# A change to a kernel

A Trainium2 kernel in Tile for eight cores. Each change is traced through the code before it is run; then its result is given, and at the end why.

## The inputs

From the reference program:

~~~python
D_MODEL = 2048
BATCH = 1
SEQ = 512
DEPTH = 1
GRID_W = 64
ROPE_THETA = 10000.0
Q_BLOCK = 128
EPS = 1e-6
HEAD_DIM = 128
HA = 8
HKV = 2
G_A = HA // HKV
HB = 8
QK_NOPE = 128
QK_ROPE = 64
V_DIM = 128
KV_RANK = 512
QK_B = QK_NOPE + QK_ROPE
W_QA = HA * HEAD_DIM
W_KA = HKV * HEAD_DIM
W_VA = HKV * HEAD_DIM
W_QB = HB * QK_B
W_CKV = KV_RANK
W_KPE = QK_ROPE
W_IN = W_QA + W_KA + W_VA + W_QB + W_CKV + W_KPE
MIX_A = HA * HEAD_DIM
MIX_B = HB * V_DIM
MIX_W = MIX_A + MIX_B
D_FF = 4 * D_MODEL
N_MOD = 6
kernel_name = "hybrid_gqa_mla_axialrope_block"
_drawn_inputs = setup_float32
def setup_float32(seed: int = 0) -> dict:
    key = jax.random.key(0)
    ks = jax.random.split(key, 20)
    f = jnp.float32
    def w(k, shape, fan_in):
        return jax.random.normal(k, shape, f) * (fan_in ** -0.5)
    def gain(k, shape):
        return 1.0 + 0.05 * jax.random.normal(k, shape, f)
    L = DEPTH
    return {
        "x": jax.random.normal(ks[0], (BATCH, SEQ, D_MODEL), f),
        "c": jax.random.normal(ks[1], (BATCH, D_MODEL), f),
        "w_ada": w(ks[2], (L, D_MODEL, N_MOD * D_MODEL), D_MODEL),
        "b_ada": 0.02 * jax.random.normal(ks[3], (L, N_MOD * D_MODEL), f),
        "g_pre_attn": gain(ks[4], (L, D_MODEL)),
        "w_in": w(ks[5], (L, D_MODEL, W_IN), D_MODEL),
        "g_q_a": gain(ks[6], (L, HEAD_DIM)),
        "g_k_a": gain(ks[7], (L, HEAD_DIM)),
        "g_ckv": gain(ks[8], (L, KV_RANK)),
        "w_kv_b": w(ks[9], (L, KV_RANK, HB * (QK_NOPE + V_DIM)), KV_RANK),
        "g_out_a": gain(ks[10], (L, MIX_A)),
        "g_out_b": gain(ks[11], (L, MIX_B)),
        "w_out": w(ks[12], (L, MIX_W, D_MODEL), MIX_W),
        "g_post_attn": gain(ks[13], (L, D_MODEL)),
        "g_pre_mlp": gain(ks[14], (L, D_MODEL)),
        "w_mlp_in": w(ks[15], (L, D_MODEL, D_FF), D_MODEL),
        "w_mlp_out": w(ks[16], (L, D_FF, D_MODEL), D_FF),
        "g_post_mlp": gain(ks[17], (L, D_MODEL)),
    }
def setup_float32(seed=0):
    import zlib
    import numpy as np
    out = dict(_drawn_inputs(seed))
    spreads = {}
    factors = {'g_pre_attn': 7.518,
     'g_q_a': 8.0,
     'g_k_a': 8.0,
     'g_ckv': 3.505,
     'g_out_a': 3.224,
     'g_out_b': 3.352}
    for name, (base, spread) in spreads.items():
        noise = np.random.default_rng([zlib.crc32(name.encode()), seed]).standard_normal(out[name].shape)
        drawn = base * np.exp(spread * noise) if base else spread * noise
        out[name] = __import__('jax').numpy.asarray(drawn.astype(out[name].dtype))
    for name, factor in factors.items():
        out[name] = (out[name] * factor).astype(out[name].dtype)
    return out
def setup_inputs():
    return {k: jnp.asarray(v).astype(jnp.bfloat16) for k, v in setup_float32(0).items()}
~~~

## The kernel

This version passes the check below.

~~~python
import numpy as np
import ml_dtypes
import concourse.bass as bass
from concourse import mybir
BF = mybir.dt.bfloat16
F32 = mybir.dt.float32
ALU = mybir.AluOpType
ACT = mybir.ActivationFunctionType
AX = mybir.AxisListType
RG = [list(range(8))]
ALL = ("core_a", "core_b", "hbm")
EPS = 1e-6
def input_shard_spec():
    return {
        "w_kv_b": (None, None, ALL),
        "w_mlp_in": (None, None, ALL),
        "w_mlp_out": (None, ALL, None),
    }
def _rope_np(dim):
    t = np.arange(512)
    row, col = (t // 64).astype(np.float32), (t % 64).astype(np.float32)
    half = dim // 2
    inv = np.float32(10000.0) ** (-np.arange(0, half, 2, dtype=np.float32) / np.float32(half))
    ar, ac = row[:, None] * inv, col[:, None] * inv
    ang = np.concatenate([ar, ar, ac, ac], axis=-1).astype(np.float32)
    def lay(a):
        return a.reshape(4, 128, dim).transpose(1, 0, 2).reshape(128, 4 * dim)
    return lay(np.cos(ang)).astype(np.float32), lay(np.sin(ang)).astype(np.float32)
def kernel(tc, ins, outs):
    nc = tc.nc
    V, S, G, T = nc.vector, nc.scalar, nc.gpsimd, nc.tensor
    out = outs[0]
    def gate(later, *earlier, sync=True):
        kind = mybir.DependencyClass.Sync if sync else mybir.DependencyClass.NoSync
        for e in earlier:
            tc.add_manual_dep(later.ins, e.ins.name, mybir.DependencyInfo(kind, mybir.DependencyReason.DATA), reason="pace")
    p = np.arange(128)
    ident = np.eye(128, dtype=np.float32)
    selY = np.zeros((128, 2, 32), np.float32)
    for t in range(2):
        for i in range(16):
            selY[np.arange(8) * 16 + i, t, t * 16 + i] = 1
    selX = np.zeros((8, 128, 2, 32), np.float32)
    for k in range(8):
        for t in range(2):
            for i in range(16):
                selX[k, 16 * k + i, t, 16 * t + i] = 1
    cb = np.concatenate([ident, selY.reshape(128, -1)], 1).astype(ml_dtypes.bfloat16)
    hh = (p[:, None] % 32 == p[None, :] % 32).astype(np.float32)
    cosA, sinA = _rope_np(128)
    cosB, sinB = _rope_np(64)
    cf = np.concatenate([np.full((128, 1), 1 / 16, np.float32), hh], 1).astype(np.float32)
    ctab = np.concatenate([cosA, sinA, cosB, sinB], 1).astype(np.float32)
    d_cb = nc.inline_tensor(cb, name="c_bf")
    d_cf = nc.inline_tensor(cf, name="c_f32")
    d_tab = nc.inline_tensor(ctab, name="c_tab")
    d_sx = nc.inline_tensor(selX.reshape(1024, 64).astype(ml_dtypes.bfloat16), name="c_selx")
    pid = nc.sync.partition_id()
    pidg = nc.gpsimd.partition_id()
    import contextlib
    es = contextlib.ExitStack()
    with es:
        sb = es.enter_context(tc.sbuf_pool(name="sb", bufs=1))
        ovp = es.enter_context(tc.sbuf_pool(name="ov", bufs=1))
        psp = es.enter_context(tc.psum_pool(name="ps", bufs=1))
        K = 1024
        def ov(shape, dt, name, kb):
            return ovp.tile(shape, dt, name=name, tag=name, offset=int(kb * K))
        def st(shape, dt=BF, name=None, tag=None, bufs=1):
            return sb.tile(shape, dt, name=name, tag=tag or name, bufs=bufs)
        def ps(name, shape, dt=F32, tag="acc"):
            return psp.tile(shape, dt, name=name, tag=tag, bufs={"acc": 4, "tp": 2, "sm": 2}[tag])
        def xchg(pairs, stream, **kw):
            with tc.collective(replica_groups=RG, shared_outs=[o[:] for o, _ in pairs], sems=len(pairs), stream=stream) as cc:
                incs = [cc.remote_dma_broadcast_einops(o[:], i, remote_sem=s, **kw) for (o, i), s in zip(pairs, cc.sems)]
                trig = list(cc.triggers)
                for (o, _), s, n in zip(pairs, cc.sems, incs):
                    cc.wait_inc(s, n, acquire=[o[:]])
            return trig
        nc.scalar.preload_act_table_set("natural_log_exp_and_others")
        ET = mybir.EngineType
        es.enter_context(tc.manual_schedule(engines={ET.PE, ET.Activation, ET.DVE, ET.Pool}))
        DS = nc.sync.dma_start
        ct = st([128, 16], BF, "ct")
        DS(out=ct[:], in_=ins["c"][0, :].rearrange("(p j) -> p j", j=16))
        consb = st([128, 192], BF, "consb")
        DS(out=consb[:, 0:128], in_=d_cb[:, 0:128])
        x = ov([128, 4, 2048], BF, "x", 0)
        xin = ins["x"][0].rearrange("(t p) d -> p t d", p=128)
        DS(out=x[:, 0, :], in_=xin[:, 0, :])
        consf = st([128, 129], F32, "consf")
        wa = ins["w_ada"][0].rearrange("(p j) n -> p j n", j=16)
        ada1 = [ov([128, 4, 512], BF, f"ada1_{k}", 64 + 4 * k) for k in range(4)]
        bsl = st([128, 6], BF, "bsl")
        ba = ins["b_ada"][0]
        for k in range(4):
            DS(out=ada1[k][:, :, 0:256], in_=wa[:, 4 * k:4 * k + 4, bass.ds(pid * 256, 256)])
            DS(out=ada1[k][:, :, 256:512], in_=wa[:, 4 * k:4 * k + 4, bass.ds(pid * 256 + 2048, 256)])
            if k == 0:
                DS(out=consf[:, 0:1], in_=d_cf[:, 0:1])
                DS(out=bsl[:, 0:2], in_=ba[bass.ds(pid * 256, 256)].rearrange("(j p) -> p j", p=128))
                DS(out=bsl[:, 2:4], in_=ba[bass.ds(pid * 256 + 2048, 256)].rearrange("(j p) -> p j", p=128))
                DS(out=bsl[:, 4:6], in_=ins["g_pre_attn"][0, bass.ds(pid * 256, 256)].rearrange("(j p) -> p j", p=128))
        for t in range(1, 4):
            DS(out=x[:, t, :], in_=xin[:, t, :])
        eps = st([128, 1], F32, "eps")
        V.memset(eps[:], EPS)
        ones = st([128, 128], BF, "ones")
        V.memset(ones[:], 1.0)
        identb = consb[:, 0:128]
        selYb = consb[:, 128:192].rearrange("p (t m) -> p t m", t=2)
        hhf = consf[:, 1:129]
        s16 = consf[:, 0:1]
        def rstd(o, ss, n, w):
            tmp = st([128, w], F32, "rstdtmp%d" % w, bufs=2)
            S.activation(tmp[:], ss, ACT.Ln, bias=eps[:, 0:1], scale=1.0 / n)
            S.activation(o, tmp[:], ACT.Exp, scale=-0.5)
        ca = st([128, 16], F32, "ca")
        ce = st([128, 16], F32, "ce")
        V.tensor_scalar(ce[:], ct[:], -1.0, 80.0, ALU.mult, ALU.min)
        S.activation(ce[:], ce[:], ACT.Exp)
        V.tensor_scalar(ce[:], ce[:], 1.0, None, ALU.add)
        V.reciprocal(ce[:], ce[:])
        V.tensor_tensor(ca[:], ce[:], ct[:], ALU.mult)
        chi = st([128, 16], BF, "chi")
        clo = st([128, 16], BF, "clo")
        V.tensor_copy(chi[:], ca[:])
        V.tensor_tensor(clo[:], ca[:], chi[:], ALU.subtract)
        crep = st([128, 16, 32], BF, "crep")
        V.tensor_copy(crep[:, :, 0:16], chi[:].unsqueeze(2).broadcast_to([128, 16, 16]))
        V.tensor_copy(crep[:, :, 16:32], clo[:].unsqueeze(2).broadcast_to([128, 16, 16]))
        def matvec(tiles, name):
            acc = ps("mv_" + name, [128, 512], tag="sm")
            for k in range(4):
                for q in range(4):
                    T.matmul(acc[32 * q:32 * q + 32, :], lhsT=crep[:, 4 * k + q, :], rhs=tiles[k][:, q, :],
                             start=(k == 0), stop=(k == 3))
            rows = ov([128, 512], F32, "mvrows" + name, 36 if name == "a" else 29)
            V.tensor_copy(rows[:], acc[:])
            return rows
        n_ev = [0]
        def evac(o, i, scale=None, e=None):
            n_ev[0] += 1
            if e == "S" or (e is None and n_ev[0] % 2):
                if scale is None:
                    return S.copy(o, i)
                return S.activation(o, i, ACT.Copy, scale=scale)
            if scale is None:
                return V.tensor_copy(o, i)
            return V.tensor_scalar(o, i, scale, None, ALU.mult)
        xT = ov([128, 16, 512], BF, "xT", 16)
        ssx = st([128, 4], F32, "ssx")
        rx = st([128, 4], F32, "rx")
        junkx = ov([128, 2048], BF, "junkx", 32)
        junk = st([128, 512], BF, "junk")
        def xsq(t):
            S.activation(junkx[:], x[:, t, :], ACT.Square, accum_out=ssx[:, t:t + 1])
        def xtr(t, gs, e):
            for g in gs:
                tp = ps("xtp", [128, 4, 128], BF, tag="acc")
                for c in range(4):
                    T.transpose(tp[:, c, :], x[:, t, (4 * g + c) * 128:(4 * g + c + 1) * 128], identb)
                evac(xT[:, 4 * g:4 * g + 4, 128 * t:128 * t + 128], tp[:], e=e[g % len(e)])
        xsq(0)
        xtr(0, range(4), "V")
        rows = matvec(ada1, "a")
        mps = ps("mps", [128, 4], tag="sm")
        for k in range(4):
            mpsw = T.matmul(mps[:, k:k + 1], lhsT=rows[:, 128 * k:128 * k + 128], rhs=s16, start=True, stop=True)
        modp = st([128, 4], F32, "modp")
        V.tensor_tensor(modp[:], mps[:], bsl[:, 0:4], ALU.add)
        modw = V.scalar_tensor_tensor(modp[:, 2:4], modp[:, 2:4], 1.0, bsl[:, 4:6], ALU.add, ALU.mult)
        modall = st([128, 8, 4], F32, "modall")
        xchg([(modall, modp[:])], None, repeat="R p f -> S p R f")
        xsq(1)
        xtr(1, range(4), "SV")
        xtr(2, range(4), "SV")
        xtr(3, range(4), "SV")
        shbf = st([128, 16], BF, "shbf")
        V.tensor_copy(shbf[:].rearrange("p (r j) -> p r j", j=2), modall[:, :, 0:2])
        shrep = [shbf[:, c:c + 1].broadcast_to([128, 128]) for c in range(16)]
        W = ov([128, 16, 520], BF, "W", 96)
        wi = ins["w_in"][0].rearrange("(c p) n -> p c n", p=128)
        for k in range(2):
            cs = slice(8 * k, 8 * k + 8)
            for d in (DS(out=W[:, cs, 0:64], in_=wi[:, cs, bass.ds(pid * 64 + 1024, 64)]),
                      DS(out=W[:, cs, 64:128], in_=wi[:, cs, bass.ds(pid * 64 + 3072, 64)]),
                      DS(out=W[:, cs, 128:136], in_=wi[:, cs, bass.ds(pid * 8 + 3584, 8)])):
                gate(d, mpsw)
        gqk = st([128, 2, 128], BF, "gqk")
        DS(out=gqk[:, 0, :], in_=ins["g_q_a"][0, :].partition_broadcast(128))
        DS(out=gqk[:, 1, :], in_=ins["g_k_a"][0, :].partition_broadcast(128))
        selX_ = st([128, 2, 32], BF, "selX")
        DS(out=selX_[:].rearrange("p a b -> p (a b)"), in_=d_sx[bass.ds(pid * 128, 128), :])
        tab = ov([128, 1536], F32, "tab", 112.5)
        DS(out=tab[:], in_=d_tab[:, :])
        DS(out=W[:, :, 136:264], in_=wi[:, :, bass.ds(pid * 128, 128)])
        DS(out=W[:, :, 264:520], in_=wi[:, :, bass.ds(pid * 192 + 1536, 256)])
        gcol = st([128, 2], BF, "gcol")
        DS(out=gcol[:, 0:1], in_=ins["g_out_a"][0, bass.ds(pid * 128, 128)].unsqueeze(1))
        DS(out=gcol[:, 1:2], in_=ins["g_out_b"][0, bass.ds(pid * 128, 128)].unsqueeze(1))
        gckv = st([128, 4], BF, "gckv")
        DS(out=gckv[:], in_=ins["g_ckv"][0].rearrange("(j p) -> p j", p=128))
        gcolf = st([128, 2], F32, "gcolf")
        gckvf = st([128, 4], F32, "gckvf")
        for c in range(16):
            evac(xT[:, c, :], xT[:, c, :], modall[:, c // 2, 2 + c % 2:3 + c % 2], e="V")
        xsq(2)
        xsq(3)
        rstd(rx[:], ssx[:], 2048, 4)
        t_cA = tab[:, 0:512].rearrange("p (t d) -> p t d", t=4)
        t_sA = tab[:, 512:1024].rearrange("p (t d) -> p t d", t=4)
        t_cB = tab[:, 1024:1280].rearrange("p (t d) -> p t d", t=4)
        t_sB = tab[:, 1280:1536].rearrange("p (t d) -> p t d", t=4)
        gtab = [ov([128, 4, 128], F32, f"gtab{k}", 118.5 + 2 * k) for k in range(4)]
        for k in range(2):
            gb = gqk[:, k, :].unsqueeze(1).broadcast_to([128, 4, 128])
            V.tensor_tensor(gtab[2 * k][:], t_cA, gb, ALU.mult)
            V.tensor_tensor(gtab[2 * k + 1][:], t_sA, gb, ALU.mult)
        psS = [ps(f"psS{t}", [128, 136]) for t in range(4)]
        bps = ps("bps", [128, 136], tag="sm")
        for c in range(16):
            T.matmul(bps[:], lhsT=shrep[c], rhs=W[:, c, 0:136], start=(c == 0), stop=(c == 15))
            for t in range(4):
                T.matmul(psS[t][:], lhsT=xT[:, c, 128 * t:128 * t + 128], rhs=W[:, c, 0:136], start=(c == 0), stop=(c == 15))
        bias = st([128, 456], F32, "bias")
        S.copy(bias[:, 0:136], bps[:])
        kvs = st([128, 4, 136], BF, "kvs")
        for t in range(4):
            kvw = V.scalar_tensor_tensor(kvs[:, t, :], psS[t][:], rx[:, t:t + 1], bias[:, 0:136], ALU.mult, ALU.add)
        kvg = ov([128, 8, 4, 136], BF, "kvg", 134.5)
        kvtrig = xchg([(kvg, kvs[:])], None, repeat="R p t f -> S p R t f")
        def proj(c0, c1, nm, tag):
            bp = ps("b" + nm, [128, c1 - c0], tag="sm")
            for c in range(16):
                T.matmul(bp[:], lhsT=shrep[c], rhs=W[:, c, c0:c1], start=(c == 0), stop=(c == 15))
            S.copy(bias[:, c0:c1], bp[:])
            def run(t):
                acc = ps("p" + nm, [128, c1 - c0], tag=tag)
                for c in range(16):
                    T.matmul(acc[:], lhsT=xT[:, c, 128 * t:128 * t + 128], rhs=W[:, c, c0:c1], start=(c == 0), stop=(c == 15))
                return acc
            return run
        big = []
        def bulk(first=None, **kw):
            d = DS(**kw)
            if first is not None:
                gate(d, first)
            if len(big) >= 3:
                gate(d, big[-3])
            big.append(d)
            return d
        wkv = st([128, 4, 256], BF, "wkv")
        bulk(first=kvtrig[0], out=wkv[:], in_=ins["w_kv_b"][0].rearrange("(c p) n -> p c n", p=128))
        wo = ov([128, 2, 2048], BF, "wo", 126.5)
        for h in range(2):
            bulk(first=kvtrig[0], out=wo[:, h, :], in_=ins["w_out"][0, bass.ds(pid * 128 + 1024 * h, 128), :])
        ada2 = []
        for gcp in range(2):
            tiles = [ov([128, 4, 512], BF, f"ada2_{gcp}_{k}", 64 + 16 * gcp + 4 * k) for k in range(4)]
            for k in range(4):
                for mm in range(2):
                    off = 2048 * (2 + 2 * gcp + mm)
                    bulk(out=tiles[k][:, :, 256 * mm:256 * mm + 256], in_=wa[:, 4 * k:4 * k + 4, bass.ds(pid * 256 + off, 256)])
            ada2.append(tiles)
        bcol = st([128, 4, 2], BF, "bcol")
        gcol3 = st([128, 3, 2], BF, "gcol3")
        for k, m in enumerate((2, 3, 4, 5)):
            gate(DS(out=bcol[:, k, :], in_=ba[bass.ds(pid * 256 + 2048 * m, 256)].rearrange("(j p) -> p j", p=128)), big[-4])
        for k, nm in enumerate(("g_post_attn", "g_pre_mlp", "g_post_mlp")):
            gate(DS(out=gcol3[:, k, :], in_=ins[nm][0, bass.ds(pid * 256, 256)].rearrange("(j p) -> p j", p=128)), big[-4])
        gate(DS(out=consb[:, 128:192], in_=d_cb[:, 128:192]), big[-4])
        gate(DS(out=consf[:, 1:129], in_=d_cf[:, 1:129]), big[-4])
        W1 = [ov([128, 8, 1024], BF, "W1a", 32), ov([128, 8, 1024], BF, "W1b", 48)]
        w1in = ins["w_mlp_in"][0].rearrange("(c p) n -> p c n", p=128)
        for c in range(8):
            bulk(out=W1[c // 4][:, 2 * (c % 4):2 * (c % 4) + 2, :], in_=w1in[:, 2 * c:2 * c + 2, :])
        def rope(o, src, ctab_, stab_, D, E, nm):
            a = st([128, 4, D], F32, "ropeA%d" % D, bufs=1)
            b = st([128, 4, D], F32, "ropeB%d" % D, bufs=1)
            E.tensor_tensor(a[:], src, ctab_, ALU.mult)
            E.tensor_tensor(b[:], src, stab_, ALU.mult)
            f = D // 4
            av = a[:].rearrange("p t (h w f) -> p (t h) w f", w=2, f=f)
            bv = b[:].rearrange("p t (h w f) -> p (t h) w f", w=2, f=f)
            oview = o.rearrange("p t (h w f) -> p (t h) w f", w=2, f=f)
            E.tensor_tensor(oview[:, :, 0, :], av[:, :, 0, :], bv[:, :, 1, :], ALU.subtract)
            E.tensor_tensor(oview[:, :, 1, :], av[:, :, 1, :], bv[:, :, 0, :], ALU.add)
        def tpose4(dst, src, D, e):
            tp = ps("tp4", [128, 512], BF, tag="tp")
            for t in range(4):
                T.transpose(tp[0:D, 128 * t:128 * t + 128], src(t), identb)
            evac(dst, tp[0:D, :], e=e)
        qaf = ov([128, 4, 128], F32, "qaf", 144)
        qproj = proj(136, 264, "qa", "acc")
        for t in range(4):
            acc = qproj(t)
            V.scalar_tensor_tensor(qaf[:, t, :], acc[:], rx[:, t:t + 1], bias[:, 136:264], ALU.mult, ALU.add)
        xown = st([128, 2, 512], BF, "xown")
        def xownf(hf, e):
            gp = ps("xo", [128, 512], tag="sm")
            for t in range(2):
                for q in range(4):
                    T.matmul(gp[32 * q:32 * q + 32, :], lhsT=selX_[:, t, :], rhs=x[:, 2 * hf + t, 512 * q:512 * q + 512], start=(t == 0), stop=(t == 1))
            evac(xown[:, hf, :], gp[:], e=e)
        ssq = st([128, 4], F32, "ssq")
        rq = st([128, 4], F32, "rq")
        for t in range(4):
            S.activation(junk[:, 0:128], qaf[:, t, :], ACT.Square, accum_out=ssq[:, t:t + 1])
        rstd(rq[:], ssq[:], 128, 4)
        scA = st([128, 4], F32, "scA")
        nscA = st([128, 4], F32, "nscA")
        S.activation(scA[:], rq[:], ACT.Copy, scale=128 ** -0.5)
        S.activation(nscA[:], rq[:], ACT.Copy, scale=-(128 ** -0.5))
        qar = st([128, 4, 128], BF, "qar")
        rope(qar[:], qaf[:], gtab[0][:], gtab[1][:], 128, V, "qa")
        qn = st([128, 4, 128], BF, "qn")
        qpf = ov([128, 4, 64], F32, "qpf", 146)
        qprojb = proj(264, 456, "qb", "sm")
        def qbp(t):
            acc = qprojb(t)
            V.scalar_tensor_tensor(qn[:, t, :], acc[:, 0:128], rx[:, t:t + 1], bias[:, 264:392], ALU.mult, ALU.add)
            V.scalar_tensor_tensor(qpf[:, t, :], acc[:, 128:192], rx[:, t:t + 1], bias[:, 392:456], ALU.mult, ALU.add)
        qbp(0)
        ckT = ov([128, 4, 512], BF, "ckT", 151)
        def ckt(c, e):
            tp = ps("tpc", [128, 512], BF, tag="tp")
            for t in range(4):
                for o in range(2):
                    T.transpose(tp[64 * o:64 * o + 64, 128 * t:128 * t + 128], kvg[:, 2 * c + o, t, 64:128], identb)
            evac(ckT[:, c, :], tp[:], gckvf[:, c:c + 1], e=e)
        ssc = st([128, 4], F32, "ssc")
        rc = st([128, 4], F32, "rc")
        def sscf(t):
            S.activation(junk[:, 0:512].rearrange("p (r c) -> p r c", r=8), kvg[:, :, t, 64:128], ACT.Square, accum_out=ssc[:, t:t + 1])
        grp = (pidg // 4) * 2
        kaf = ov([128, 4, 128], F32, "kaf", 149)
        va = st([128, 4, 128], BF, "va")
        kpf = st([128, 4, 64], F32, "kpf")
        G.tensor_copy(kaf[:].rearrange("p t (r c) -> p r t c", r=2), kvg[:, bass.ds(grp, 2), :, 0:64])
        G.tensor_copy(kpf[:].rearrange("p t (r c) -> p r t c", r=8), kvg[:, :, :, 128:136])
        G.tensor_copy(va[:].rearrange("p t (r c) -> p r t c", r=2), kvg[:, bass.ds(grp + 4, 2), :, 0:64])
        G.tensor_copy(gckvf[:], gckv[:])
        kpr = st([128, 4, 64], BF, "kpr")
        rope(kpr[:], kpf[:], t_cB, t_sB, 64, G, "kp")
        ssk = st([128, 4], F32, "ssk")
        rk = st([128, 4], F32, "rk")
        for t in range(4):
            S.activation(junk[:, 0:128], kaf[:, t, :], ACT.Square, accum_out=ssk[:, t:t + 1])
        rstd(rk[:], ssk[:], 128, 4)
        for t in range(4):
            S.activation(kaf[:, t, :], kaf[:, t, :], ACT.Copy, scale=rk[:, t:t + 1])
        kar = st([128, 4, 128], BF, "kar")
        ckt(0, "V")
        ckt(1, "S")
        qbp(1)
        ckt(2, "V")
        ckt(3, "S")
        rope(kar[:], kaf[:], gtab[2][:], gtab[3][:], 128, V, "ka")
        qaT = st([128, 512], BF, "qaT")
        kaT = st([128, 512], BF, "kaT")
        tpose4(qaT[:], lambda t: qar[:, t, :], 128, "V")
        xownf(0, "S")
        xownf(1, "S")
        for t in range(4):
            sscf(t)
        rstd(rc[:], ssc[:], 512, 4)
        tpose4(kaT[:], lambda t: kar[:, t, :], 128, "V")
        G.tensor_copy(gcolf[:], gcol[:])
        kvb = st([128, 4, 256], BF, "kvb")
        def kvmm(t, e):
            acc = ps("kvps", [128, 256], tag="sm")
            for c in range(4):
                T.matmul(acc[:], lhsT=ckT[:, c, 128 * t:128 * t + 128], rhs=wkv[:, c, :], start=(c == 0), stop=(c == 3))
            evac(kvb[:, t, :], acc[:], rc[:, t:t + 1], e=e)
        kpT = st([64, 512], BF, "kpT")
        knT = st([128, 512], BF, "knT")
        qnT = st([128, 512], BF, "qnT")
        qpT = st([64, 512], BF, "qpT")
        qpr = st([128, 4, 64], BF, "qpr")
        grows = ov([128, 4, 512], BF, "grows", 96)
        msend = st([128, 4, 2], F32, "msend")
        mgat = st([128, 8, 4, 2], F32, "mgat")
        mgb = st([128, 8, 4, 2], BF, "mgb")
        def gates_col(gcp, rows):
            mp = ps("mp", [128, 4], tag="tp")
            for k in range(4):
                T.matmul(mp[:, k:k + 1], lhsT=rows[:, 128 * k:128 * k + 128], rhs=s16, start=True, stop=True)
            V.tensor_tensor(msend[:, 2 * gcp:2 * gcp + 2, :].rearrange("p a b -> p (a b)"), mp[:], bcol[:, 2 * gcp:2 * gcp + 2, :].rearrange("p a b -> p (a b)"), ALU.add)
        def gates_send():
            V.tensor_tensor(msend[:, 0, :], msend[:, 0, :], gcol3[:, 0, :], ALU.mult)
            V.scalar_tensor_tensor(msend[:, 2, :], msend[:, 2, :], 1.0, gcol3[:, 1, :], ALU.add, ALU.mult)
            V.tensor_tensor(msend[:, 3, :], msend[:, 3, :], gcol3[:, 2, :], ALU.mult)
            xchg([(mgat, msend[:])], None, repeat="R p a b -> S p R a b")
        def gates_bc(m):
            if m == 0:
                V.tensor_copy(mgb[:], mgat[:])
            gp = ps("gp", [128, 512], tag="sm")
            for j in range(4):
                for q in range(4):
                    T.matmul(gp[32 * q:32 * q + 32, 128 * j:128 * j + 128], lhsT=mgb[:, 2 * q + j // 2, m, j % 2:j % 2 + 1].broadcast_to([128, 32]),
                             rhs=identb, start=True, stop=True)
            evac(grows[:, m, :], gp[:])
        scB = 192 ** -0.5
        rls = st([128, 2, 4], F32, "rls")
        Ps, PTs, oTs, zrs = {}, {}, {}, {}
        def score(u):
            h, t = u // 4, u % 4
            qs = slice(128 * t, 128 * t + 128)
            s_ps = ps("s_ps", [128, 512])
            if h == 0:
                T.matmul(s_ps[:], lhsT=qaT[:, qs], rhs=kaT[:], start=True, stop=True)
            else:
                T.matmul(s_ps[:], lhsT=qnT[:, qs], rhs=knT[:], start=True, stop=False)
                T.matmul(s_ps[:], lhsT=qpT[:, qs], rhs=kpT[:], start=False, stop=True)
            mx = st([128, 1], F32, "mx", bufs=4)
            V.reduce_max(mx[:], s_ps[:], axis=AX.X)
            nm = st([128, 1], F32, "nm", bufs=4)
            V.tensor_scalar(nm[:], mx[:], nscA[:, t:t + 1] if h == 0 else -scB, None, ALU.mult)
            P = st([128, 512], BF, "P", bufs=4)
            ls = st([128, 1], F32, "ls", bufs=8)
            S.activation(P[:], s_ps[:], ACT.Exp, bias=nm[:, 0:1], scale=scA[:, t:t + 1] if h == 0 else scB, accum_out=ls[:, 0:1])
            Ps[u] = (P, ls)
        def trans(u, e):
            h, t = u // 4, u % 4
            P, ls = Ps[u]
            if t % 2 == 0:
                PTs[u // 2] = st([128, 4, 256], BF, "PT", bufs=2)
            tp = ps("tpp", [128, 4, 128], BF, tag="tp")
            for c in range(4):
                T.transpose(tp[:, c, :], P[:, 128 * c:128 * c + 128], identb)
            evac(PTs[u // 2][:, :, 128 * (t % 2):128 * (t % 2) + 128], tp[:], e=e)
            V.reciprocal(rls[:, h, t:t + 1], ls[:])
        def pv(g):
            h = g // 2
            o_ps = ps("o_ps", [128, 256], tag="sm")
            for c in range(4):
                T.matmul(o_ps[:], lhsT=va[:, c, :] if h == 0 else kvb[:, c, 128:256], rhs=PTs[g][:, c, :], start=(c == 0), stop=(c == 3))
            oT = st([128, 256], BF, "oT", bufs=3)
            sq = st([128, 256], BF, "sq", bufs=3)
            V.tensor_scalar(oT[:], o_ps[:], gcolf[:, h:h + 1], None, ALU.mult)
            S.activation(sq[:], o_ps[:], ACT.Square)
            zs = [ov([128, 2050], BF, f"zs{g}{tt}", (0, 0, 8.125, 80.5)[g] + 4.0625 * tt) for tt in range(2)]
            oTs[g] = (oT, sq, zs)
        def zproj(g, tt, tag="acc"):
            h = g // 2
            oT, sq, zs = oTs[g]
            t = 2 * (g % 2) + tt
            r = rls[:, h, t:t + 1]
            sp = ps("ssp", [128, 1], tag="tp")
            T.matmul(sp[:], lhsT=sq[:, 128 * tt:128 * tt + 128], rhs=ones[:, 0:1], start=True, stop=True)
            V.tensor_scalar(zs[tt][:, 2048:2049], sp[:], r, r, ALU.mult, ALU.mult)
            V.tensor_copy(zs[tt][:, 2049:2050], ones[:, 0:1])
            for n in range(4):
                acc = ps("zacc", [128, 512], tag=tag)
                T.matmul(acc[:], lhsT=oT[:, 128 * tt:128 * tt + 128], rhs=wo[:, h, 512 * n:512 * n + 512], start=True, stop=True)
                evac(zs[tt][:, 512 * n:512 * n + 512], acc[:], r)
        ZR = [[16.25, 20.375, 24.5, 104], [64, 68.125, 72.25, 76.375]]
        def zsend(hf):
            pairs = []
            for h in range(2):
                zs = oTs[2 * h + hf][2]
                zr = [ov([128, 2050], BF, f"zr{h}{hf}{tt}", ZR[hf][2 * h + tt]) for tt in range(2)]
                pairs += [(zr[tt], zs[tt][:]) for tt in range(2)]
                zrs[2 * h + hf] = zr
            xchg(pairs, "z", rearrange="R (S i) c -> S (R i) c")
        def row_ss(src):
            ss = st([128, 1], F32, "rr", bufs=2)
            S.activation(junk[:], src, ACT.Square, accum_out=ss[:])
            hp = ps("hp", [128, 1], tag="tp")
            T.matmul(hp[:], lhsT=hhf, rhs=ss[:], start=True, stop=True)
            return hp
        def rstdb(o, ss, b):
            tmp = st([128, 1], F32, "rstdtmp1", bufs=2)
            S.activation(tmp[:], ss, ACT.Ln, bias=b[:, 0:1], scale=1.0 / 2048)
            S.activation(o, tmp[:], ACT.Exp, scale=-0.5)
        x1s, h2g = {}, {}
        htrig = []
        def post(hf):
            ssz = ps("ssz", [128, 2], tag="tp")
            psz = []
            for h in range(2):
                zr = zrs[2 * h + hf]
                pz = ps(f"pz{h}", [128, 512], tag="sm")
                for tt in range(2):
                    for q in range(4):
                        T.matmul(pz[32 * q:32 * q + 32, :], lhsT=selYb[:, tt, :], rhs=zr[tt][:, 512 * q:512 * q + 512], start=(tt == 0), stop=(tt == 1))
                for tt in range(2):
                    for q in range(4):
                        T.matmul(ssz[32 * q:32 * q + 32, h:h + 1], lhsT=selYb[:, tt, :], rhs=zr[tt][:, 2048:2049], start=(tt == 0), stop=(tt == 1))
                psz.append(pz)
            za = ov([128, 512], F32, f"za{hf}", 144 + 2 * hf)
            S.copy(za[:], psz[0][:])
            lab = st([128, 2], F32, "lab", bufs=2)
            S.activation(lab[:], ssz[:], ACT.Ln, bias=eps[:, 0:1], scale=1.0 / 1024)
            ebias = st([128, 1], F32, "ebias", bufs=2)
            V.tensor_scalar(ebias[:], ssz[:, 1:2], EPS / 1024, EPS * EPS, ALU.mult, ALU.add)
            rat = st([128, 1], F32, "rat", bufs=2)
            V.tensor_tensor(rat[:], lab[:, 1:2], lab[:, 0:1], ALU.subtract)
            S.activation(rat[:], rat[:], ACT.Exp, scale=0.5)
            zt = ov([128, 512], F32, f"zt{hf}", 155)
            V.scalar_tensor_tensor(zt[:], za[:], rat[:, 0:1], psz[1][:], ALU.mult, ALU.add)
            yield
            rz = st([128, 1], F32, "rz", bufs=2)
            hp = row_ss(zt[:])
            V.tensor_tensor(zt[:], zt[:], grows[:, 0, :], ALU.mult)
            rstdb(rz[:], hp[:], ebias)
            x1 = ov([128, 512], F32, f"x1_{hf}", 151 + 2 * hf)
            V.scalar_tensor_tensor(x1[:], zt[:], rz[:, 0:1], xown[:, hf, :], ALU.mult, ALU.add)
            x1s[hf] = x1
            yield
            r2 = st([128, 1], F32, "r2", bufs=2)
            hp = row_ss(x1[:])
            V.tensor_tensor(zt[:], x1[:], grows[:, 2, :], ALU.mult)
            rstdb(r2[:], hp[:], eps)
            h2 = st([128, 512], BF, "h2", bufs=1)
            V.scalar_tensor_tensor(h2[:], zt[:], r2[:, 0:1], grows[:, 1, :], ALU.mult, ALU.add)
            yield
            tp = ps("h2tp", [128, 4, 128], BF, tag="tp")
            for j in range(4):
                T.transpose(tp[:, j, :], h2[:, 128 * j:128 * j + 128], identb)
            hs = st([128, 4, 128], BF, "h2s", bufs=2)
            S.copy(hs[:, 0:2, :], tp[:, 0:2, :])
            V.tensor_copy(hs[:, 2:4, :], tp[:, 2:4, :])
            hg = ov([128, 8, 4, 128], BF, f"h2g{hf}", (112.5, 134.5)[hf])
            htrig.extend(xchg([(hg, hs[:])], "h", repeat="R p j f -> S p R j f"))
            h2g[hf] = hg
        uT = ov([128, 8, 512], BF, "uT", 142.5)
        def mlp1(hf, m):
            acc = ps("uacc", [128, 256])
            for q in range(4):
                for j in range(4):
                    kc = 4 * q + j
                    T.matmul(acc[:].rearrange("p (r f) -> p r f", r=8), lhsT=W1[kc // 8][:, kc % 8, 128 * m:128 * m + 128],
                             rhs=h2g[hf][:, :, j, 32 * q:32 * q + 32], start=(kc == 0), stop=(kc == 15))
            ur = st([128, 256], BF, "ur", bufs=2)
            S.activation(ur[:].rearrange("p (t r i) -> p r t i", t=2, r=8), acc[:].rearrange("p (r t i) -> p r t i", r=8, t=2), ACT.Relu)
            V.tensor_tensor(uT[:, m, 256 * hf:256 * hf + 256], ur[:], ur[:], ALU.mult)
        yrs, ypss = {}, {}
        def mlp2(hf, n):
            ys = ov([128, 2, 512], BF, f"ys{hf}{n}", 64 + 2 * n + 8 * hf)
            yr = ov([128, 2, 512], BF, f"yr{hf}{n}", 80 + 2 * n + 8 * hf)
            for tt in range(2):
                t = 2 * hf + tt
                acc = ps("yacc", [128, 512])
                for m in range(8):
                    T.matmul(acc[:], lhsT=uT[:, m, 128 * t:128 * t + 128], rhs=W2[m // 4][:, m % 4, 512 * n:512 * n + 512], start=(m == 0), stop=(m == 7))
                evac(ys[:, tt, :], acc[:])
            xchg([(yr, ys[:])], "y", rearrange="R (S i) t c -> S (R i) t c")
            yrs[hf, n] = yr
        def ysum(hf, n):
            if hf not in ypss:
                ypss[hf] = ps(f"Y{hf}", [128, 512], tag="sm")
            for tt in range(2):
                T.matmul(ypss[hf][32 * n:32 * n + 32, :], lhsT=selYb[:, tt, :], rhs=yrs[hf, n][:, tt, :], start=(tt == 0), stop=(tt == 1))
        def final(hf, yps):
            ry = st([128, 1], F32, "ry", bufs=2)
            hp = row_ss(yps[:])
            of = ov([128, 512], F32, f"of{hf}", 104 + 2 * hf)
            V.tensor_tensor(of[:], yps[:], grows[:, 3, :], ALU.mult)
            rstdb(ry[:], hp[:], eps)
            ob = ov([128, 512], BF, f"ob{hf}", 108 + hf)
            V.scalar_tensor_tensor(ob[:], of[:], ry[:, 0:1], x1s[hf][:], ALU.mult, ALU.add)
            og = ov([128, 8, 512], BF, f"og{hf}", (112.5, 134.5)[hf])
            xchg([(og, ob[:])], "o", repeat="R p f -> S p R f")
            for q in range(4):
                for tt in range(2):
                    r0 = 256 * hf + 128 * tt
                    eng = (nc.sync, nc.scalar)[tt] if hf else nc.sync
                    eng.dma_start(out=out[0, r0:r0 + 128, 512 * q:512 * q + 512].rearrange("(r i) c -> i r c", i=16),
                                  in_=og[32 * q + 16 * tt:32 * q + 16 * tt + 16, :, :])
        for u in range(4):
            score(u)
        qbp(2)
        kvmm(0, "S")
        kvmm(1, "V")
        trans(0, "V")
        qbp(3)
        rope(qpr[:], qpf[:], t_cB, t_sB, 64, G, "qp")
        trans(1, "S")
        kvmm(2, "V")
        kvmm(3, "S")
        pv(0)
        trans(2, "V")
        tpose4(kpT[:], lambda t: kpr[:, t, :], 64, "S")
        tpose4(knT[:], lambda t: kvb[:, t, 0:128], 128, "V")
        trans(3, "S")
        tpose4(qnT[:], lambda t: qn[:, t, :], 128, "V")
        tpose4(qpT[:], lambda t: qpr[:, t, :], 64, "S")
        score(4)
        score(5)
        score(6)
        score(7)
        pv(1)
        rows0 = matvec(ada2[0], "b0")
        zproj(0, 0, "sm")
        trans(4, "S")
        gates_col(0, rows0)
        trans(5, "V")
        rows1 = matvec(ada2[1], "b1")
        pv(2)
        zproj(0, 1)
        gates_col(1, rows1)
        gates_send()
        zproj(2, 0)
        trans(6, "S")
        zproj(2, 1)
        trans(7, "V")
        zsend(0)
        pv(3)
        gates_bc(0)
        zproj(1, 0)
        gates_bc(1)
        gates_bc(2)
        zproj(1, 1)
        p0, p1 = post(0), post(1)
        next(p0)
        zproj(3, 0)
        next(p0)
        zproj(3, 1)
        zsend(1)
        next(p0)
        next(p0, None)
        W2 = [ov([128, 4, 2048], BF, f"W2_{k}", 16 * k) for k in range(2)]
        w2in = ins["w_mlp_out"][0].rearrange("(c p) n -> p c n", p=128)
        for k in range(2):
            for m in range(4):
                bulk(first=htrig[0] if k + m == 0 else None, out=W2[k][:, m, :], in_=w2in[:, 4 * k + m, :])
        next(p1)
        gates_bc(3)
        for m in range(8):
            mlp1(0, m)
            if 1 <= m <= 3:
                next(p1, None)
        for m in range(8):
            mlp1(1, m)
        mlp2(0, 0)
        mlp2(0, 1)
        for n in range(2, 4):
            mlp2(0, n)
            ysum(0, n - 2)
        mlp2(1, 0)
        ysum(0, 2)
        mlp2(1, 1)
        ysum(0, 3)
        final(0, ypss[0])
        for n in range(2, 4):
            mlp2(1, n)
            ysum(1, n - 2)
        ysum(1, 2)
        ysum(1, 3)
        final(1, ypss[1])
~~~

## The check

Each version is built for the chip and then run in the instruction-level simulator with its race detector on. The run must end, and the outputs must be finite and agree with the reference within bounds. A version can fail by a data race, a semaphore race, a deadlock, NaN or inf, wrong values, a read of memory that it has not written, or a refusal by the build. The simulator fills memory that was never written with NaN and refuses most reads of bytes that still belong to an earlier tile. Tile gives a tile its slot at its first write; tiles of one tag take their slots in the order in which the code first writes them, while other ready work may be reordered; a deadlock over slots is found when the kernel is built. The race detector takes semaphore waits and drains, with what follows from them, as order. Queue order serves between TensorE's matmuls and transposes, except in the row-tile case below; on another engine it does not order a compute instruction's write after an earlier compute instruction's read, whatever the distance. It also counts as data races, when nothing orders them, two engines on one PSUM bank and 32-partition quadrant, reads included; two matmuls from different row tiles of one tiling mode into one bank and quadrant; and two Pool instructions in which different Q7 cores both read or both write the same 16 partitions, the cores being counted from each operand's start partition. A wait on an engine's compute instruction covers its earlier compute instructions. Most reads of SBUF or PSUM bytes last written under another tensor's name are refused, padding included.

## Change 1, to the kernel above

~~~diff
--- before.py
+++ after.py
@@ -275,11 +275,16 @@
         w1in = ins["w_mlp_in"][0].rearrange("(c p) n -> p c n", p=128)
         for c in range(8):
             bulk(out=W1[c // 4][:, 2 * (c % 4):2 * (c % 4) + 2, :], in_=w1in[:, 2 * c:2 * c + 2, :])
-        def rope(o, src, ctab_, stab_, D, E, nm):
+        def rope(o, src, ctab_, stab_, D, E, nm, rs=None):
             a = st([128, 4, D], F32, "ropeA%d" % D, bufs=1)
             b = st([128, 4, D], F32, "ropeB%d" % D, bufs=1)
-            E.tensor_tensor(a[:], src, ctab_, ALU.mult)
-            E.tensor_tensor(b[:], src, stab_, ALU.mult)
+            if rs is None:
+                E.tensor_tensor(a[:], src, ctab_, ALU.mult)
+                E.tensor_tensor(b[:], src, stab_, ALU.mult)
+            else:
+                for t in range(4):
+                    E.scalar_tensor_tensor(a[:, t, :], src[:, t, :], rs[:, t:t + 1], ctab_[:, t, :], ALU.mult, ALU.mult)
+                    E.scalar_tensor_tensor(b[:, t, :], src[:, t, :], rs[:, t:t + 1], stab_[:, t, :], ALU.mult, ALU.mult)
             f = D // 4
             av = a[:].rearrange("p t (h w f) -> p (t h) w f", w=2, f=f)
             bv = b[:].rearrange("p t (h w f) -> p (t h) w f", w=2, f=f)
@@ -348,23 +353,23 @@
         for t in range(4):
             S.activation(junk[:, 0:128], kaf[:, t, :], ACT.Square, accum_out=ssk[:, t:t + 1])
         rstd(rk[:], ssk[:], 128, 4)
-        for t in range(4):
-            S.activation(kaf[:, t, :], kaf[:, t, :], ACT.Copy, scale=rk[:, t:t + 1])
         kar = st([128, 4, 128], BF, "kar")
         ckt(0, "V")
+        sscf(0)
         ckt(1, "S")
         qbp(1)
+        rope(kar[:], kaf[:], gtab[2][:], gtab[3][:], 128, V, "ka", rk)
+        sscf(1)
+        sscf(2)
         ckt(2, "V")
         ckt(3, "S")
-        rope(kar[:], kaf[:], gtab[2][:], gtab[3][:], 128, V, "ka")
+        sscf(3)
+        rstd(rc[:], ssc[:], 512, 4)
         qaT = st([128, 512], BF, "qaT")
         kaT = st([128, 512], BF, "kaT")
         tpose4(qaT[:], lambda t: qar[:, t, :], 128, "V")
         xownf(0, "S")
         xownf(1, "S")
-        for t in range(4):
-            sscf(t)
-        rstd(rc[:], ssc[:], 512, 4)
         tpose4(kaT[:], lambda t: kar[:, t, :], 128, "V")
         G.tensor_copy(gcolf[:], gcol[:])
         kvb = st([128, 4, 256], BF, "kvb")
@@ -571,41 +576,41 @@
                                   in_=og[32 * q + 16 * tt:32 * q + 16 * tt + 16, :, :])
         for u in range(4):
             score(u)
+        kvmm(0, "V")
+        kvmm(1, "S")
         qbp(2)
-        kvmm(0, "S")
-        kvmm(1, "V")
+        kvmm(2, "V")
+        kvmm(3, "S")
         trans(0, "V")
         qbp(3)
         rope(qpr[:], qpf[:], t_cB, t_sB, 64, G, "qp")
         trans(1, "S")
-        kvmm(2, "V")
-        kvmm(3, "S")
+        tpose4(kpT[:], lambda t: kpr[:, t, :], 64, "V")
+        tpose4(knT[:], lambda t: kvb[:, t, 0:128], 128, "S")
         pv(0)
         trans(2, "V")
-        tpose4(kpT[:], lambda t: kpr[:, t, :], 64, "S")
-        tpose4(knT[:], lambda t: kvb[:, t, 0:128], 128, "V")
+        tpose4(qnT[:], lambda t: qn[:, t, :], 128, "S")
+        rows0 = matvec(ada2[0], "b0")
         trans(3, "S")
-        tpose4(qnT[:], lambda t: qn[:, t, :], 128, "V")
-        tpose4(qpT[:], lambda t: qpr[:, t, :], 64, "S")
+        tpose4(qpT[:], lambda t: qpr[:, t, :], 64, "V")
         score(4)
         score(5)
         score(6)
         score(7)
         pv(1)
-        rows0 = matvec(ada2[0], "b0")
-        zproj(0, 0, "sm")
+        rows1 = matvec(ada2[1], "b1")
+        gates_col(0, rows0)
         trans(4, "S")
-        gates_col(0, rows0)
-        trans(5, "V")
-        rows1 = matvec(ada2[1], "b1")
-        pv(2)
-        zproj(0, 1)
         gates_col(1, rows1)
         gates_send()
+        trans(5, "V")
+        pv(2)
+        zproj(0, 0)
+        trans(6, "S")
+        zproj(0, 1)
+        trans(7, "V")
         zproj(2, 0)
-        trans(6, "S")
         zproj(2, 1)
-        trans(7, "V")
         zsend(0)
         pv(3)
         gates_bc(0)
@@ -614,23 +619,20 @@
         gates_bc(2)
         zproj(1, 1)
         p0, p1 = post(0), post(1)
-        next(p0)
+        for _ in range(4):
+            next(p0, None)
         zproj(3, 0)
-        next(p0)
         zproj(3, 1)
         zsend(1)
-        next(p0)
-        next(p0, None)
         W2 = [ov([128, 4, 2048], BF, f"W2_{k}", 16 * k) for k in range(2)]
         w2in = ins["w_mlp_out"][0].rearrange("(c p) n -> p c n", p=128)
         for k in range(2):
             for m in range(4):
-                bulk(first=htrig[0] if k + m == 0 else None, out=W2[k][:, m, :], in_=w2in[:, 4 * k + m, :])
-        next(p1)
+                bulk(first=htrig[0] if k == 0 and m < 3 else None, out=W2[k][:, m, :], in_=w2in[:, 4 * k + m, :])
         gates_bc(3)
         for m in range(8):
             mlp1(0, m)
-            if 1 <= m <= 3:
+            if 2 <= m <= 5:
                 next(p1, None)
         for m in range(8):
             mlp1(1, m)
~~~

### Trace

**Step 1. The diff in order.**
- `rope` gains `rs`; with it, eight `scalar_tensor_tensor` fill `ropeA128`/`ropeB128` slice by slice.
- The in-place scaling of `kaf` on S is gone; the "ka" rope gets `rk` and moves up. The `sscf` calls and `rstd(rc…)` move up, between and just after the `ckt` calls (`junk`, `ssc`, `rc`).
- The `kvmm` calls move before or just after `qbp(2)` (tag "sm", `kvb`); `tpose4` calls move and swap engines (tag "tp").
- `rows0`/`rows1` matvecs move up (tag "sm", `mvrowsb0`/`mvrowsb1`, both at 29 KiB); `gates_col(0, rows0)` now follows the second matvec. `zproj(0,0)` uses "acc"; the zproj and trans calls are reordered.
- All four `next(p0)` run before `zproj(3,0)`.
- Three W2 loads are gated on `htrig[0]`, not one.
- The separate `next(p1)` is gone; the loop advances p1 at `2 <= m <= 5` (`za1`, `zt1`, `x1_1`, `h2g1`).

**Step 2. Is the new rope legal and fed?** `E` is V, `src` is `kaf`, fp32 in SBUF, `rs[:, t:t+1]` a [128,1] fp32 scalar, and `gtab[2]` and `gtab[3]` are [128,4,128] fp32 in SBUF. All start at partition 0, so the two SBUF inputs share a quadrant. `rstd(rk[:], ssk[:], 128, 4)` precedes the call in the text and writes all four columns. Scaling each row before or after the rotation is the same product, since the rotation mixes columns of one (p, t) row only. The slices t = 0..3 fill all of `a` and `b`. The buffers have one slot each, whose previous "qa" user is finished earlier on V.

**Step 3. The moved statistics.** `sscf(0)` reads `kvg`, complete after its exchange, and writes `ssc[:, 0:1]`. Calls 0, 1, 2 and 3 all come before `rstd(rc…)`, whose first reader is the evac of `kvmm(0)`, much later. The `junk` rewrites are on S with dependencies that Tile tracks. Closed.

**Step 4. "sm" and "tp" slots, two each.** "sm" tiles run: xo, xo, kvmm 0, kvmm 1, qb 2, kvmm 2, kvmm 3, qb 3, o_ps 0, mv_b0, o_ps 1, mv_b1. Each third tile needs an earlier one evacuated, and each evacuation sits in its engine's text beside its matmuls. For example kvmm 3 needs qb 2 freed by two V instructions placed before kvmm 2's evac. On the "tp" side, `tpose4(kpT…)`, knT, trans 2, qnT, trans 3 and qpT likewise each evacuate at once. `kvb` is complete before `tpose4(knT…)`, and `qpf` has all four slices before the Pool rope.

**Step 5. P, PT and oT rotation.** P has four slots: trans 0..3 all precede `score(4)`. PT has two: trans(4) needs `pv(0)` done, trans(6) needs `pv(1)`; both are earlier. oT has three: `pv(3)` needs `zproj(0,0)` and `zproj(0,1)`, both earlier. This closes.

**Step 6. Do rows0 and rows1 collide?** `rows = ov([128, 512], F32, "mvrows" + name, 36 if name == "a" else 29)` puts both at 29..31 KiB. Now `rows1 = matvec(ada2[1], "b1")` is written before `gates_col(0, rows0)` reads rows0. V's copy into rows1 must therefore wait for four later PE matmuls of `gates_col(0)`. Is that a cycle? PE reaches those matmuls after `pv(1)` and the b1 matmuls. mv_b1 needs mv_b0 freed, which V's earlier rows0 copy does. The "mp" tile needs a slot, and the trans(3) tile's is freed by an earlier S evac. Nothing on PE up to `gates_col(0)` needs the stalled V copy or anything after it. So it is a stall across queues, not a cycle, provided the builder lets a later text reader release rows0. The xT bytes beneath are last read by `qbp(3)`, which comes earlier.

**Step 7. p0 run to the end early.** The stages of `post(0)` read `grows` 0, 2 and 1, filled by `gates_bc(0..2)` before. They read `zrs[0]` and `zrs[2]`, set by `zsend(0)`. `htrig[0]` exists before the W2 loop. The extra gates on W2 point to an earlier trigger. Nothing here waits on p1.

**Step 8. p1 moved into the mlp1 loop: which bytes does its first stage touch?** `za = ov([128, 512], F32, f"za{hf}", 144 + 2 * hf)` gives, for hf = 1, 146 KiB; 512 × 4 bytes = 2 KiB, so 146..148. `uT = ov([128, 8, 512], BF, "uT", 142.5)` is 8 × 512 × 2 = 8 KiB, so 142.5..150.5. za1 lies wholly inside uT. Under the old text `next(p1)` ran before any `mlp1`, so za1 was written, and read for the last time by the `zt` line, before uT's first write. Does the new order keep that?

- m = 0: `mlp1(0, 0)` ends with V writing `uT[:, 0, 0:256]`. uT takes its bytes.
- m = 1: `uT[:, 1, 0:256]` is written.
- m = 2: `uT[:, 2, 0:256]` is written, then the first `next(p1, None)` traces `S.copy(za[:], psz[0][:])` into 146..148.

za1 can take these bytes only when uT is released, after all of uT's accessors. Those include the writes of `mlp1(1, m)` and the reads of `mlp2(0, n)` and `mlp2(1, n)`.

**Step 9. Follow the wait.** `mlp1(1, m)` reads `h2g[hf]` for hf = 1. That comes from p1's last stage, the exchange of `h2s`, which needs h2, x1_1, zt1, and so za1. The chain is: za1 write waits for uT's release; the release waits for `mlp1(1, …)`; `mlp1(1, …)` waits for h2g1; h2g1 waits for za1. It is closed by data, independent of timing.
Could the S copy go ahead of uT's first write? ACT and DVE are under `manual_schedule`, and the copy follows the Relu of `mlp1(0, 2)` on S. V's squaring into uT for m = 0 feeds on an earlier Relu, and `ur` has two slots, so the Relu of m = 2 needs the slot of m = 0 released by V's write to uT. uT is therefore live before za1 in any order that keeps S's queue.

**Step 10. Other p1 buffers.** zt1 at 155..157 and x1_1 at 153..155 lie beyond uT. Four advances at m = 2, 3, 4, 5 do finish the generator with its three yields. They do not undo the overlap.

**Step 11. Weighing.** The rows0/rows1 overlap is only a stall. The za1/uT overlap is a cycle on every schedule and is a slot wait, which is found when the kernel is built. No earlier race or illegal operand was found. The forecast is a deadlock, on the write of za1 inside the live range of uT.

Verdict before the run: it deadlocks (chance of passing: 4 in 100).

### Result

The version deadlocked.

~~~text
concourse.bass_interp.DeadlockException: Deadlock detected!
Tile za1_1541 (needed by I-1542, InstTensorCopy from kernel.py::498) is waiting for a slot of tag 'za1' (without tag= or offset=, a tile's tag is its name) of pool 'ov' (bufs=1); live tiles on the bytes of that tag's free slots: uT_794.
If tiles on the same bytes must be live at the same time, give one of them other bytes, for example with offset= or a larger ring window.
Core 0, ins I-1544, InstActivation from kernel.py::500 deadlocked waiting for instruction I-1542, InstTensorCopy from kernel.py::498 to start in instruction I-1544
Core 0, ins I-1546, InstTensorScalarPtr from kernel.py::502 deadlocked waiting for instruction I-1544, InstActivation from kernel.py::500 to complete in instruction I-1546
Core 0, ins I-1548, InstTensorTensor from kernel.py::504 deadlocked waiting for instruction I-1544, InstActivation from kernel.py::500 to complete in instruction I-1548
Core 0, ins I-1548, InstTensorTensor from kernel.py::504 deadlocked waiting for instruction I-1546, InstTensorScalarPtr from kernel.py::502 to start in instruction I-1548
Core 0, ins I-1549, InstActivation from kernel.py::505 deadlocked waiting for instruction I-1548, InstTensorTensor from kernel.py::504 to complete in instruction I-1549
Core 0, ins I-1549, InstActivation from kernel.py::505 deadlocked waiting for instruction I-1544, InstActivation from kernel.py::500 to start in instruction I-1549
Core 0, ins I-1551, InstTensorScalarPtr from kernel.py::507 deadlocked waiting for instruction I-1542, InstTensorCopy from kernel.py::498 to complete in instruction I-1551
Core 0, ins I-1551, InstTensorScalarPtr from kernel.py::507 deadlocked waiting for instruction I-1549, InstActivation from kernel.py::505 to complete in instruction I-1551
Core 0, ins I-1551, InstTensorScalarPtr from kernel.py::507 deadlocked waiting for instruction I-1548, InstTensorTensor from kernel.py::504 to start in instruction I-1551
[cut]
~~~

## Trying a fix

Steps 8 and 9 found this fault. The message's za1_1541, needed by I-1542, is the za1 of step 8 at 146..148 KiB. The live tile uT_794 holds 142.5..150.5 KiB. Moving za1 to 100..102 KiB keeps the change's place for p1.

~~~diff
--- before.py
+++ after.py
@@ -495,5 +495,5 @@
                         T.matmul(ssz[32 * q:32 * q + 32, h:h + 1], lhsT=selYb[:, tt, :], rhs=zr[tt][:, 2048:2049], start=(tt == 0), stop=(tt == 1))
                 psz.append(pz)
-            za = ov([128, 512], F32, f"za{hf}", 144 + 2 * hf)
+            za = ov([128, 512], F32, f"za{hf}", (144, 100)[hf])
             S.copy(za[:], psz[0][:])
             lab = st([128, 2], F32, "lab", bufs=2)
~~~

Of earlier tiles only W (96..112.25 KiB) covers 100..102, and qbp(3) is its last reader. grows ends at 100, zr10's neighbour and of0 start at 104, so za1 no longer waits for uT. za0 stays at 144 and dies in p0, before uT. x1_1 at 153 and zt1 at 155 lie past uT. No pool grows. The remaining risk is a second fault behind this one, in the reordered exchanges or slot rotations; none was found. Chance of passing: 88 in 100.

The patched version passed the check.

The run confirms that `za1` at 100 to 102 KiB ends the deadlock and that nothing hid behind it in the simulator; the patched version was not run on a chip. The patch cures the fault for the check and gives up no part of the change. The forecast's "zr10's neighbour" is the tile `zr101` at 104 KiB.

## Why change 1 failed

The rule that decides the case is that a tile waits until the live tiles on its bytes are released, after their last use; the message shows that wait. Before the change, `next(p1)` stood before every `mlp1`, so `za1` had been written and read for the last time before uT's first write.

On a chip. The build stops while the instructions are being ordered, so no program exists and nothing reaches a chip.

The trace in hindsight. Steps 8 and 9 decided it. Step 6 rested on builder behaviour ("provided the builder lets a later text reader release rows0"). The patched version keeps both `mvrows` tiles at 29 KiB and that order, so its pass shows that this order makes no cycle. The same pass bears out steps 2 to 5 and 7 in the simulator, since the patch leaves those lines alone.

To carry over. When a block is moved past the first write of a tile placed with `offset=`, list the byte ranges of every tile the block writes. Check that none overlaps a tile now live whose release waits on the moved block's result, or on an instruction that stands behind the waiting write in its engine's queue.
